# A change to a kernel

A Trainium2 kernel in raw Bass. Each change is traced through the code before it is run; then its result is given, and at the end why.

## The inputs

From the reference program:

~~~python
D_MODEL = 1024
BATCH = 1
SEQ = 512
DEPTH = 1
CHUNK = 64
Q_BLOCK = 128
EPS = 1e-6
NEG_INF = -1e30
MLA_HEADS = 8
MLA_Q_RANK = 384
MLA_KV_RANK = 256
MLA_NOPE_DIM = 64
MLA_ROPE_DIM = 32
MLA_V_DIM = 64
ROPE_BASE = 10000.0
SWA_Q_HEADS = 16
SWA_KV_HEADS = 2
SWA_GROUP = SWA_Q_HEADS // SWA_KV_HEADS
SWA_HEAD_DIM = 64
SWA_WINDOW = 128
SWA_WINDOW_CHUNKS = SWA_WINDOW // CHUNK
REL_BUCKETS = 32
REL_MAX_DIST = 128
D_FF = 2816
N_BRANCHES = 2
IN_SIZES = (MLA_Q_RANK, MLA_KV_RANK, MLA_ROPE_DIM,
            SWA_Q_HEADS * SWA_HEAD_DIM, SWA_KV_HEADS * SWA_HEAD_DIM, SWA_KV_HEADS * SWA_HEAD_DIM)
D_IN = sum(IN_SIZES)
IN_SPLIT_POINTS = tuple(int(s) for s in np.cumsum(IN_SIZES)[:-1])
MLA_OUT = MLA_HEADS * MLA_V_DIM
SWA_OUT = SWA_Q_HEADS * SWA_HEAD_DIM
kernel_name = "chunk_causal_hybrid_mla_swa_block"
_drawn_inputs = setup_inputs
def setup_inputs(seed: int = 0) -> dict:
    key = jax.random.key(seed)
    ks = jax.random.split(key, 24)
    def dense(k, fan_in, fan_out):
        return jax.random.normal(k, (DEPTH, fan_in, fan_out), jnp.float32) * fan_in ** -0.5
    def gain(k, dim):
        return 1.0 + 0.01 * jax.random.normal(k, (DEPTH, dim), jnp.float32)
    return {
        "x": jax.random.normal(ks[0], (BATCH, SEQ, D_MODEL), jnp.float32),
        "ffn1_norm": gain(ks[1], D_MODEL),
        "ffn1_w1": dense(ks[2], D_MODEL, D_FF),
        "ffn1_w3": dense(ks[3], D_MODEL, D_FF),
        "ffn1_w2": dense(ks[4], D_FF, D_MODEL),
        "mix_norm": gain(ks[5], D_MODEL),
        "w_in": dense(ks[6], D_MODEL, D_IN),
        "mla_q_norm": gain(ks[7], MLA_Q_RANK),
        "mla_w_uq": dense(ks[8], MLA_Q_RANK, MLA_HEADS * (MLA_NOPE_DIM + MLA_ROPE_DIM)),
        "mla_kv_norm": gain(ks[9], MLA_KV_RANK),
        "mla_w_ukv": dense(ks[10], MLA_KV_RANK, MLA_HEADS * (MLA_NOPE_DIM + MLA_V_DIM)),
        "rel_table": 0.5 * jax.random.normal(ks[11], (REL_BUCKETS, SWA_Q_HEADS), jnp.float32),
        "swa_sinks": 0.5 * jax.random.normal(ks[12], (DEPTH, SWA_Q_HEADS), jnp.float32),
        "w_gate": dense(ks[13], D_MODEL, N_BRANCHES * D_MODEL),
        "w_o_mla": dense(ks[14], MLA_OUT, D_MODEL),
        "w_o_swa": dense(ks[15], SWA_OUT, D_MODEL),
        "w_out": dense(ks[16], D_MODEL, D_MODEL),
        "ffn2_norm": gain(ks[17], D_MODEL),
        "ffn2_w1": dense(ks[18], D_MODEL, D_FF),
        "ffn2_w3": dense(ks[19], D_MODEL, D_FF),
        "ffn2_w2": dense(ks[20], D_FF, D_MODEL),
        "final_norm": 1.0 + 0.01 * jax.random.normal(ks[21], (D_MODEL,), jnp.float32),
    }
def setup_inputs(seed=0):
    import zlib
    import numpy as np
    out = dict(_drawn_inputs(seed))
    spreads = {}
    factors = {'ffn1_norm': 8.0,
     'mix_norm': 8.0,
     'mla_q_norm': 22.916,
     'mla_kv_norm': 25.453,
     'swa_sinks': 8.0,
     'ffn2_norm': 47.033,
     'final_norm': 30.078,
     'rel_table': 3.924}
    for name, (base, spread) in spreads.items():
        noise = np.random.default_rng([zlib.crc32(name.encode()), seed]).standard_normal(out[name].shape)
        drawn = base * np.exp(spread * noise) if base else spread * noise
        out[name] = __import__('jax').numpy.asarray(drawn.astype(out[name].dtype))
    for name, factor in factors.items():
        out[name] = (out[name] * factor).astype(out[name].dtype)
    return out
~~~

## The kernel

This version passes the check below. Parts that the changes do not touch are left out, as marked.

~~~python
import concourse.bass as bass
from concourse import mybir
from contextlib import ExitStack
import numpy as np
D, S, FF = 1024, 512, 2816
P = 128
KD = D // P
EPS = 1e-6
CHUNK = 64
NC = S // CHUNK
TT = S // P
NEG = -1e30
QR, KVR, ROPE, NOPE, VD = 384, 256, 32, 64, 64
# ... lines 14 to 17 left out
BAND = 2 * CHUNK
NDIST = BAND + CHUNK - 1
PARTS = (8, 8, 6)
UNIT = 8 * P
LINE = 4 * S
STAGED, SPLIT = 4, 2
U_KS, U_VS, U_QS, U_FILL, U_OA, U_OB, U_OUT, U_MIX = 0, 1, 2, 10, 36, 40, 48, 56
G_QS, G_FILL, G_OA, G_OB, G_OUT, G_MIX = 2, 10, 49, 57, 65, 73
FFN_UNITS = 2 * sum(PARTS) + KD * len(PARTS)
MIX_U = MIX_G = FFN_UNITS
FFN2_U, FFN2_G = MIX_U + U_MIX, MIX_G + G_MIX
UNITS = FFN2_U + FFN_UNITS
LAST_F = PARTS[-1]
LAST_U, LAST_G = UNITS - KD, FFN2_G + FFN_UNITS - KD
HALF = S // 2
ROW_TILES, ROW_COLS = HALF // P, D // 2
# ... lines 34 to 45 left out
def fillers():
    plan = [halves("latent", 0) + [("latent", 1, 0)],
# ... lines 48 to 52 left out
            [("newton", 0, "kv"), ("scale", 0, "kv"), ("gate", 0, 1), ("round", 0, "kv"), ("latent", 4, 0)],
# ... lines 54 to 69 left out
    total, spent, at = sum(cost[p[0]] for p in todo), 0, 0
    for n in range(steps):
        plan.append([])
        while at < len(todo) and (spent + cost[todo[at][0]] / 2) * steps < total * (n + 1):
# ... lines 74 to 82 left out
def group_of(kind, t, part):
    if kind in ("latent", "gate"):
        return (kind, t) if part == 1 else None
    return (kind, part) if kind in ("sum", "kpe") else (kind, t) if kind in ("uk", "uv", "uq") else None
def numbers():
    pieces = [p for slot in fillers() for p in slot] + halves("gate", 2 * KD - 1)
    units, groups, ends = {}, {}, {}
    for piece in pieces:
        group, unit = group_of(*piece), unit_of(*piece[:2])
        if group:
            groups[group] = G_FILL + len(groups)
        if unit:
            units.setdefault(unit, U_FILL + len(units))
            ends[units[unit]] = piece, (groups[group] + 1 if group else None)
# ... lines 97 to 112 left out
def used_up(kind, t, part):
    unit = UNIT_AT.get(unit_of(kind, t))
    return unit if unit is not None and LAST_PIECE[unit][0] == (kind, t, part) else None
# ... lines 116 to 118 left out
def trunk_layer(nc, x_t, gains, final_row, ffn1_w1, ffn1_w3, ffn1_w2, ffn2_w1, ffn2_w3, ffn2_w2, w_in, w_kpe, w_uk,
# ... lines 120 to 124 left out
    with ExitStack() as ctx:
        def sb(name, shape, dt=f32, scope=ctx, align=32):
            return scope.enter_context(nc.sbuf_tensor(name, shape, dt, align_bytes=align))
        def sem(name):
            return ctx.enter_context(nc.semaphore(name))
# ... lines 130 to 135 left out
        idn = sb("idn", [P, P])
# ... lines 137 to 152 left out
        sq = sb("sq", [P, 2, S])
# ... lines 154 to 157 left out
        with ExitStack() as ffn:
            h_hi = sb("h_hi", [P, max(PARTS), S], f32r, ffn, align=LINE)
            h_lo = sb("h_lo", [P, max(PARTS), S], f32r, ffn, align=LINE)
            a_rms = sb("a_rms", [P, 2, S], f32, ffn)
            silu = sb("silu", [P, 2, S], f32, ffn)
            hid = sb("hid", [P, 2, S], f32, ffn)
            hot = sb("hot", [BUCKETS, NDIST], f32, ffn)
            rel = sb("rel", [BUCKETS, SH], f32, ffn)
            rel_rows = sb("rel_rows", [SH, NDIST], f32, ffn)
            end_hi = sb("end_hi", [P, KD, LAST_F * P], f32r, ffn, align=LINE)
# ... lines 168 to 176 stand in the diff
            lat_half = sb("lat_half", [P, S], f32, r)
            lat_hi = sb("lat_hi", [P, 5, S], f32r, r, align=LINE)
            lat_lo = sb("lat_lo", [P, 5, S], f32r, r, align=LINE)
        with ExitStack() as r:
            summed = sb("summed", [P, 2 * KD + 1, S], f32r, r, align=LINE)
        gates = sb("gates", [P, 2 * KD + 1, S], f32, mix)
# ... lines 183 to 202 left out
        bank = [ctx.enter_context(nc.psum_tensor(f"bank{b}", [P, S], f32)) for b in range(8)]
        O_BANK, S_BANK, T_BANK, RMS_BANK = 2, 4, 6, 6
# ... lines 205 to 210 left out
        def group_bank(n):
            return bank[(n + (BANK_TURN if n >= MIX_G + G_OA else 0)) % 4]
# ... lines 213 to 243 left out
        om_hi_done, om_ready = sem("om_hi_done"), sem("om_ready")
        head_hi_done, head_ready = sem("head_hi_done"), sem("head_ready")
        gate_tanh = sem("gate_tanh")
        sum_made, sum_hi_done, sum_ready = sem("sum_made"), sem("sum_hi_done"), sem("sum_ready")
        end_hi_done, end_lo_done = sem("end_hi_done"), sem("end_lo_done")
        end_ready, end_read, end_sq, end_acc, end_clear = (
# ... lines 250 to 256 stand in the diff
        NORM_TILES = (KD, KD, KVR // P, QR // P, KD)
        NORM_X1, NORM_MIX, NORM_KV, NORM_Q, NORM_X2 = range(5)
        sq_base = [sum(NORM_TILES[:n]) for n in range(6)]
        norm_width = (D, D, KVR, QR, D)
        summed_at = {NORM_X1: (ss_ready, 1), NORM_MIX: (ss_ready, 2), NORM_KV: (grp_ready, MIX_G + GROUP_AT["sum", "kv"] + 1),
                     NORM_Q: (grp_ready, MIX_G + GROUP_AT["sum", "q"] + 1), NORM_X2: (ss_ready, 3)}
# ... lines 263 to 266 left out
        EPS_PART = EPS * D / P
# ... lines 268 to 275 left out
        def loop(eng, n, body, first=0, last=0):
            for i in range(first):
                body(i)
            if n - last - first == 1:
                body(first)
            elif n - last > first:
                with eng.Fori(first, n - last) as i:
                    body(i)
            for i in range(n - last, n):
# ... lines 285 to 303 left out
        out_cols = out[0].rearrange("(k p c) -> k p c", k=KD, p=P)
        out_rows = out[1].rearrange("(t p d) -> t p d", t=ROW_TILES, p=P)
        y_rows = [v[:, :, :].rearrange("p a b -> p (a b)") for v in (a_rms, silu)]
        gain_row = bias[:, :, :, :].rearrange("p a b c -> p (a b c)")
        PIECE = D // 4
        def piece_cols(piece):
# ... lines 310 to 315 stand in the diff
        first_sq = [v[:, n, :] for v in (sq, a_rms, silu, hid) for n in range(2)]
        def first_cols(n):
            return slice(FIRST[n][0] * P, FIRST[n][1] * P)
        def first_split(u, n):
            return slice(u * UNIT + FIRST[n][0] * P, u * UNIT + FIRST[n][1] * P)
        def first_load(eng, u, n):
# ... lines 322 to 327 left out
        def _(sp):
# ... lines 329 to 352 left out
            def first_loads():
# ... lines 354 to 366 left out
                for to, of in ((one, ones), (idn, ident)):
# ... lines 368 to 412 left out
            sp.dma_start(gain_row, final_row.to_broadcast([P, D])).then_inc(row_in, 16)
# ... lines 414 to 417 left out
            for first, end in SENT:
                sp.wait_ge(out_made, end)
                sp.dma_start(out_cols[first:end].rearrange("k p c -> p k c"), x[:, first:end, 0:HALF])\
                    .then_inc(out_sent, 16)
            for j in range(ROW_TILES):
                for piece in range(2):
                    sp.wait_ge(row_made, 2 * j + piece + 1)
                    sp.dma_start(out_rows[j, :, piece_cols(piece)], y_rows[j][:, piece_cols(piece)])\
                        .then_inc(out_sent, 16)
            sp.wait_ge(out_sent, 16 * (len(SENT) + 3 * ROW_TILES))
        @block.gpsimd
        def _(pool):
# ... lines 430 to 435 left out
            def add_square(n, t, i=0):
# ... lines 437 to 440 left out
                pool.tensor_tensor(acc[:, n % 2, :], acc[:, n % 2, :], sq[:, s % 2, :], ALU.add)\
# ... lines 442 to 446 left out
            def ffn_program(fb, n, bring=None):
                if n is None:
                    pool.memset(acc_end[:, :], EPS_PART).then_inc(end_clear, 1)
                for p, nf in enumerate(PARTS):
# ... lines 451 to 484 left out
            def filler(kind, t, part):
                rope_rows = slice(NOPE, P)
                if kind == "latent" and part == 1:
                    n, first = (NORM_KV, 0) if t < 2 else (NORM_Q, 2)
# ... lines 489 to 517 left out
            for k in range(KD):
# ... lines 519 to 521 left out
                pool.tensor_tensor(acc_end[:, :], acc_end[:, :], sq_end[:, k % 2, :], ALU.add).then_inc(end_acc, 1)
        @block.scalar
        def _(act):
# ... lines 525 to 535 left out
            def square(n, src, t, i=0):
                s = sq_base[n] + t
                nc.scalar.activation(sq[:, s % 2, :], src, ACT.Square).then_inc(sq_done, 1)
            def square_free(n, t, i=0):
                wait_past(act, acc_done, sq_base[n] + t - 1 + 4 * i)
            def scale_hi(layer, t, i=0):
                k = 4 * i + t
                nc.scalar.activation(xg_hi[:, k, :], x[:, k, :], ACT.Copy,
                                     scale=gain[:, layer * KD + k, :]).then_inc(xg_hi_done, 1)
            def up_tile(u, g, f, j, i):
                split_hi(u + SPLIT, i)
                act.wait_ge(grp_read, g + 1 + 4 * i)
                nc.scalar.activation(silu[:, j, :], a_rms[:, j, :], ACT.Tanh, scale=0.5).then_inc(tanh_done, 1)
                split_hi(u + 1 + SPLIT, i)
                act.wait_ge(grp_read, g + 2 + 4 * i)
                nc.scalar.activation(h_hi[:, 2 * i + j, :], hid[:, j, :], ACT.Copy).then_inc(h_hi_done, 1)
# ... lines 552 to 569 left out
            def x_norm_root(n, ahead=()):
# ... lines 571 to 574 left out
                nc.scalar.activation(rms[:, :], bank[RMS_BANK][:, :], ACT.Ln, scale=1.0 / D).then_inc(x_log, 1)
                act.wait_ge(x_log, X_NORMS.index(n) + 1)
                nc.scalar.activation(rms[:, :], rms[:, :], ACT.Exp, scale=-0.5).then_inc(x_root, 1)
            def ffn_program(u, g, fb, of, n, layer):
                for p, nf in enumerate(PARTS):
# ... lines 580 to 582 left out
                    if p == 0:
# ... lines 584 to 589 left out
                        for j in range(2):
# ... lines 591 to 596 left out
                            nc.scalar.activation(h_hi[:, j, :], hid[:, j, :], ACT.Copy).then_inc(h_hi_done, 1)
# ... lines 598 to 625 left out
            for k in range(KD):
                if k == 1:
                    split_hi(2)
                nc.scalar.activation(first_sq[k], x[:, k, :], ACT.Square).then_inc(sq_done, 1)
# ... lines 630 to 632 left out
            def exponentials(n):
# ... lines 634 to 643 left out
                else:
                    i = m_step(n)[1]
                    keys = query_keys(i)
                    nc.scalar.activation(probs[:, n % 2, 0:keys], b[:, 0:keys], ACT.Exp, bias=nmax[:, n % 2, 0:1],
                                         scale=q_scale[:, i:i + 1], accum_out=den[:, n % 2, 0:1]).then_inc(exp_done, 1)
# ... lines 649 to 675 left out
            def filler(kind, t, part):
                if kind == "latent" and part == 1:
                    n, first = (NORM_KV, 0) if t < 2 else (NORM_Q, 2)
                    act.wait_ge(grp_read, g + GROUP_AT["latent", t] + 1)
                    square_free(n, t - first)
                    square(n, lat[:, t, :], t - first)
                    if t >= 2:
                        nc.scalar.activation(lat_hi[:, t, :], lat[:, t, :], ACT.Copy, scale=gain[:, 4 * KD + t, :])\
                            .then_inc(q_hi_done, 1)
                elif kind == "root" and part == "kv":
                    act.wait_ge(grp_read, g + GROUP_AT["sum", "kv"] + 1)
                    nc.scalar.activation(lat_root, lat_half[:, :], ACT.Ln, scale=-2.0).then_inc(lat_log, 1)
                    act.wait_ge(lat_log, 1)
                    nc.scalar.activation(lat_root, lat_root, ACT.Exp, scale=-0.5).then_inc(lat_rooted, 1)
                elif kind == "split":
                    split_hi(u + UNIT_AT[part, t])
# ... lines 692 to 699 left out
                elif kind == "round":
                    act.wait_ge(lat_scaled, 1)
                    for k in LATENT[part][1]:
# ... lines 703 to 725 left out
                elif kind == "tanh" or kind == "gate" and part == 1 and t >= EARLY_GATES:
                    act.wait_ge(grp_read, g + GROUP_AT["gate", t] + 1)
                    nc.scalar.activation(gate_at(t), gate_at(t), ACT.Tanh, scale=0.5).then_inc(gate_tanh, 1)
            def split_next(pieces):
                for piece in pieces:
                    if used_up(*piece) is not None and used_up(*piece) + SPLIT not in SPLIT_IN_SLOT:
                        split_hi(u + used_up(*piece) + SPLIT)
# ... lines 733 to 746 left out
            for n in range(STEPS):
# ... lines 748 to 754 left out
                for piece in PLAN[n + 1]:
                    if piece in AHEAD_OF_EXP:
                        filler(*piece)
# ... lines 758 to 766 left out
                for piece in PLAN[n]:
                    if piece[0] == "latent":
                        filler(*piece)
                for piece in PLAN[n + 1]:
                    if piece[0] != "latent" and piece not in AHEAD_OF_EXP:
                        filler(*piece)
# ... lines 773 to 791 left out
            loop(act, 2, ob_tiles, first=1)
# ... lines 793 to 796 left out
            nc.scalar.preload_act_table_set(LOG_EXP)
            for k in range(KD):
                if k + AHEAD < KD:
                    end_split(k + AHEAD)
                act.wait_ge(end_read, k + 1)
                if k >= 2:
                    act.wait_ge(end_acc, k - 1)
                nc.scalar.activation(sq_end[:, k % 2, :], x[:, k, 0:HALF], ACT.Square).then_inc(end_sq, 1)
                nc.scalar.activation(x[:, k, 0:HALF], x[:, k, 0:HALF], ACT.Copy, scale=gain[:, 3 * KD + k, :])\
                    .then_inc(out_scaled, 1)
            def root_end():
                act.wait_ge(end_summed, 1)
                nc.scalar.activation(rms[:, 0:HALF], bank[END_SUM][:, 0:HALF], ACT.Ln, scale=1.0 / D).then_inc(x_log, 1)
                act.wait_ge(x_log, len(X_NORMS) + 1)
                nc.scalar.activation(rms[:, 0:HALF], rms[:, 0:HALF], ACT.Exp, scale=-0.5).then_inc(end_root, 1)
            for j in range(ROW_TILES):
                for d in range(2):
# ... lines 814 to 829 stand in the diff
                act.wait_ge(row_scaled, j + 1)
                act.dma_start(out_rows[j, :, row_cols(0)], y_rows[j][:, row_cols(0)]).then_inc(out_sent, 16)
        @block.vector
        def _(dve):
            def end_split(k):
                dve.wait_ge(end_hi_done, k + 1)
                nc.vector.scalar_tensor_tensor(out=end_lo[:, k, :], in0=staged[:, (LAST_U + k) % STAGED, 0:LAST_F * P],
                                               scalar=0.25, in1=end_hi[:, k, :].bitcast(f32),
# ... lines 838 to 852 left out
            def variance(n, b, signal):
                dve.wait_ge(*summed_at[n])
                nc.vector.tensor_scalar(var[:, :], b[:, 0:TT], 1.0 / norm_width[n], EPS, ALU.mult, ALU.add)\
                    .then_inc(signal, 1)
            def query_scales():
# ... lines 858 to 868 left out
                done(nc.vector.scalar_tensor_tensor(out=rstd[:, :], in0=corr[:, :], scalar=1.5, in1=rstd[:, :],
                                                    op0=ALU.add, op1=ALU.mult))
# ... lines 871 to 873 left out
            def newton(r, sums, half_squared, step, done, signal):
                nc.vector.tensor_tensor(half_squared, r, r, ALU.mult).then_inc(step, 1)
                dve.wait_ge(step, 2 * done + 1)
                nc.vector.scalar_tensor_tensor(out=half_squared, in0=sums, scalar=-0.5 / D, in1=half_squared,
                                               op0=ALU.mult, op1=ALU.mult).then_inc(step, 1)
                dve.wait_ge(step, 2 * done + 2)
                nc.vector.scalar_tensor_tensor(out=r, in0=half_squared, scalar=1.5, in1=r, op0=ALU.add, op1=ALU.mult)\
# ... lines 881 to 890 left out
            def read_a(g, j, i):
                dve.wait_ge(grp_ready, g + 1 + 4 * i)
                nc.vector.tensor_tensor(a_rms[:, j, :], group_bank(g)[:, :], rms[:, :], ALU.mult).then_inc(grp_read, 1)
            def finish_silu(f, j, i):
                dve.wait_ge(tanh_done, f + 1 + 2 * i)
                nc.vector.scalar_tensor_tensor(out=silu[:, j, :], in0=silu[:, j, :], scalar=1.0, in1=a_rms[:, j, :],
                                               op0=ALU.add, op1=ALU.mult).then_inc(silu_step, 1)
                dve.wait_ge(silu_step, 2 * f + 1 + 4 * i)
                nc.vector.tensor_tensor(silu[:, j, :], silu[:, j, :], rms[:, :], ALU.mult).then_inc(silu_step, 1)
            def read_b(g, f, j, i):
# ... lines 901 to 903 left out
                nc.vector.tensor_tensor(hid[:, j, :], group_bank(g)[:, :], silu[:, j, :], ALU.mult).then_inc(grp_read, 1)
# ... lines 905 to 910 left out
            def down_tiles(u, g, factor, layer, i):
                for j in range(4):
                    k = 4 * i + j
                    dve.wait_ge(grp_ready, g + j + 1 + 4 * i)
                    nc.vector.scalar_tensor_tensor(out=x[:, k, :], in0=group_bank(g + j)[:, :], scalar=factor,
                                                   in1=x[:, k, :], op0=ALU.mult, op1=ALU.add).then_inc(grp_read, 1)
# ... lines 917 to 919 left out
            def ffn_program(u, g, fb, layer, n, bring=None):
                for p, nf in enumerate(PARTS):
# ... lines 922 to 946 left out
                    else:
                        loop(dve, nf // 2, up, last=1 if u + 2 * nf == LAST_U else 0)
# ... lines 949 to 1002 left out
            def scores(n):
# ... lines 1004 to 1011 left out
                if n < W_STEPS:
                    c, kv = n // 2, n % 2
                    tiles = b[:, :].rearrange("p (t k) -> p t k", t=4)
                    first = CHUNK if c == 0 else 0
# ... lines 1016 to 1060 left out
            def filler(kind, t, part):
# ... lines 1062 to 1068 left out
                elif kind == "sum" and part == "kv":
                    dve.wait_ge(grp_ready, g + gg + 1)
                    nc.vector.tensor_scalar(lat_half[:, :], filler_bank(gg)[:, :], -0.5 / KVR, -0.5 * EPS,
                                            ALU.mult, ALU.add).then_inc(grp_read, 1)
# ... lines 1073 to 1086 left out
                elif kind == "newton":
# ... lines 1088 to 1092 left out
                    nc.vector.scalar_tensor_tensor(out=lat_root, in0=root_sq[:, :], scalar=1.5, in1=lat_root,
                                                   op0=ALU.add, op1=ALU.mult).then_inc(lat_step, 1)
# ... lines 1095 to 1107 left out
                elif kind == "rest":
                    for k in LATENT[part][1]:
# ... lines 1110 to 1112 left out
                elif kind == "kpe" and part == 0:
# ... lines 1114 to 1135 left out
                elif kind == "gate" and part == 1:
# ... lines 1137 to 1142 left out
            def split_next(pieces):
                for piece in pieces:
                    if used_up(*piece) is not None and used_up(*piece) + SPLIT not in SPLIT_IN_SLOT:
                        split_lo(u + used_up(*piece) + SPLIT)
# ... lines 1147 to 1171 left out
            for piece in PLAN[0]:
                filler(*piece)
            for n in range(STEPS):
# ... lines 1175 to 1191 left out
                for piece in PLAN[n + 1]:
                    filler(*piece)
# ... lines 1194 to 1198 left out
            for d in range(KD):
# ... lines 1200 to 1205 left out
                nc.vector.scalar_tensor_tensor(out=gate_at(2 * d), in0=gate_at(2 * d), scalar=1.0,
                                               in1=group_bank(g + G_OA + d)[:, :], op0=ALU.add, op1=ALU.mult)\
# ... lines 1208 to 1210 left out
            def ob_tiles(i):
                for j in range(4):
# ... lines 1213 to 1216 left out
                    nc.vector.scalar_tensor_tensor(out=gate_at(2 * k + 1), in0=gate_at(2 * k + 1), scalar=1.0,
                                                   in1=group_bank(g + G_OB + j)[:, :], op0=ALU.add, op1=ALU.mult)\
# ... lines 1219 to 1221 left out
                    nc.vector.tensor_tensor(gsum[:, j % 2, :], gate_at(2 * k), gate_at(2 * k + 1), ALU.add)\
                        .then_inc(sum_made, 1)
            loop(dve, 2, ob_tiles, first=1)
# ... lines 1225 to 1228 left out
            for k in range(KD):
# ... lines 1230 to 1232 left out
                nc.vector.tensor_tensor(x[:, k, 0:HALF], group_bank(LAST_G + k)[:, 0:HALF], x[:, k, 0:HALF], ALU.add)\
                    .then_inc(end_read, 1)
            def finish_columns():
                dve.wait_ge(end_root, 1)
                newton(rms[:, 0:HALF], bank[END_SUM][:, 0:HALF], root_sq[:, 0:HALF], end_step, 0, end_rms)
                dve.wait_ge(out_scaled, KD)
                for k in range(KD):
                    nc.vector.tensor_tensor(x[:, k, 0:HALF], x[:, k, 0:HALF], rms[:, 0:HALF], ALU.mult)\
# ... lines 1241 to 1251 stand in the diff
                dve.wait_ge(row_root, j + 1)
                dve.wait_ge(row_step, 2 * j + 1)
                nc.vector.scalar_tensor_tensor(out=tok_half[:, one_col], in0=tok_root[:, one_col],
                                               scalar=tok_part[:, one_col], in1=tok_root[:, one_col],
                                               op0=ALU.mult, op1=ALU.mult).then_inc(row_step, 1)
                dve.wait_ge(row_step, 2 * j + 2)
                nc.vector.scalar_tensor_tensor(out=tok_rstd[:, one_col], in0=tok_half[:, one_col], scalar=1.5,
                                               in1=tok_root[:, one_col], op0=ALU.add, op1=ALU.mult)\
                    .then_inc(row_rstd, 1)
                dve.wait_ge(row_rstd, j + 1)
            dve.wait_ge(row_in, 16)
            for j in range(ROW_TILES):
                first, second = (group_bank(LAST_G + KD + 2 * j + d) for d in range(2))
                dve.wait_ge(row_ready, 2 * j + 1)
                nc.vector.tensor_tensor(y_rows[j][:, row_cols(0)], first[:, :], gain_row[:, row_cols(0)], ALU.mult)\
                    .then_inc(row_gained, 1)
                if j == 0:
                    finish_columns()
                dve.wait_ge(row_sq, 2 * j + 1)
                nc.vector.tensor_scalar(tok_part[:, j:j + 1], tok_sq[:, 2 * j:2 * j + 1], 1.0 / D, EPS,
                                        ALU.mult, ALU.add).then_inc(row_part, 1)
                token_root(j)
                for piece in range(2):
                    nc.vector.scalar_tensor_tensor(out=y_rows[j][:, piece_cols(piece)],
                                                   in0=second[:, piece * PIECE:(piece + 1) * PIECE],
                                                   scalar=tok_rstd[:, j:j + 1], in1=gain_row[:, piece_cols(piece)],
                                                   op0=ALU.mult, op1=ALU.mult).then_inc(row_made, 1)
        @block.tensor
        def _(pe):
            def three(o, w_cols, u, hi, lo, start, stop):
                wh, wl = w_hi[:, u % SPLIT, w_cols], w_lo[:, u % SPLIT, w_cols]
                nc.tensor.matmul(o, wh, hi, start=start, stop=False)
                nc.tensor.matmul(o, wh, lo, start=False, stop=False)
                return nc.tensor.matmul(o, wl, hi, start=False, stop=stop)
            def unit_ready(u, i=0):
                pe.wait_ge(lo_done, u + 1 + 4 * i)
            def bank_free(g, i=0):
                wait_past(pe, grp_read, g - 3 + 4 * i)
                return group_bank(g)
            def product(u, g, src, nk, i=0, arrive=None):
                unit_ready(u, i)
                o = bank_free(g, i)[:, :]
                for k in range(nk):
                    if arrive:
                        pe.wait_ge(arrive[0], arrive[1] + k + 1)
                    last = three(o, slice(k * P, (k + 1) * P), u, *src(k), k == 0, k == nk - 1)
                last.then_inc(grp_ready, 1)
            def pair_product(u, g, src, nk, i=0, arrive=None):
                for half in range(2):
                    for j in range(2):
# ... lines 1302 to 1304 left out
                        for k in range(half * nk // 2, (half + 1) * nk // 2):
                            if arrive and j == 0:
                                pe.wait_ge(arrive[0], arrive[1] + k + 1)
                            last = three(group_bank(g + j)[:, :], slice(k * P, (k + 1) * P), u + j, *src(k),
                                         k == 0, k == nk - 1)
                        if half == 1:
                            last.then_inc(grp_ready, 1)
            def from_x(k):
                return xg_hi[:, k, :], xg_lo[:, k, :]
            def from_hidden(k):
                return h_hi[:, k, :], h_lo[:, k, :]
# ... lines 1316 to 1329 left out
            def sum_squares(n, b, signal):
                pe.wait_ge(acc_done, sq_base[n + 1])
                for t in range(TT):
                    last = nc.tensor.matmul(b[:, t:t + 1], acc[:, n % 2, norm_rows(t)], ones_32[:, 0:1],
                                            start=True, stop=True)
                last.then_inc(signal, 1)
            def ffn_program(u, g, fb, layer, n, bring=None):
                for p, nf in enumerate(PARTS):
# ... lines 1338 to 1368 left out
            def first_pair():
                for pair in range(KD // 2):
                    for j in range(2):
# ... lines 1372 to 1380 left out
                        for k in (2 * pair, 2 * pair + 1):
# ... lines 1382 to 1389 left out
                            last = nc.tensor.matmul(bank[j][:, :], first_wlo[:, cols], xg_hi[:, k, :],
                                                    start=False, stop=k == KD - 1)
                        if pair == KD // 2 - 1:
                            last.then_inc(grp_ready, 1)
# ... lines 1394 to 1398 left out
            def band_scores(c):
# ... lines 1400 to 1405 left out
                for pair in range(SG // 2):
                    for kv in range(SKV):
                        rows = slice(kv * SD, (kv + 1) * SD)
                        last = nc.tensor.matmul(bank[S_BANK + kv][:, pair * BAND:(pair + 1) * BAND],
                                                qs[rows, pair, c, :, :].rearrange("p a b -> p (a b)"),
                                                ks[rows, c * CHUNK:c * CHUNK + BAND], start=True, stop=True)
                        if pair == SG // 2 - 1:
                            last.then_inc(s_ready, 1)
# ... lines 1414 to 1435 left out
            for w in range(U_QS, U_FILL):
                product(u + w, g + w, from_x, KD)
                if w == 3:
                    pe.wait_ge(grp_read, g + U_VS + 1)
                    pe.wait_ge(rel_copied, 1)
                    for c in range(NC):
                        last = nc.tensor.transpose(bank[S_BANK + c // 4][:, (c % 4) * P:(c % 4 + 1) * P],
                                                   vs_t[:, c * CHUNK:c * CHUNK + BAND], idn[:, :])
                    last.then_inc(vband_banked, 1)
            def transposes(n):
# ... lines 1446 to 1452 left out
                for t in range(4 if n < W_STEPS else m_step(n)[1] + 1):
                    last = nc.tensor.transpose(b[:, t * P:(t + 1) * P], probs[:, n % 2, t * P:(t + 1) * P], idn[:, :])
                last.then_inc(t_ready, 1)
# ... lines 1456 to 1483 left out
            def half_product(uu, r, half):
# ... lines 1485 to 1487 left out
                for k in range(4 * half, 4 * half + 4):
                    last = three(filler_bank(r)[:, :], slice(k * P, (k + 1) * P), uu, *from_x(k), k == 0, k == KD - 1)
                if half == 1:
                    last.then_inc(grp_ready, 1)
            def filler(kind, t, part):
                gg = GROUP_AT.get((kind, t) if kind in ("latent", "gate") else group_of(kind, t, part))
                if kind == "latent":
                    half_product(u + UNIT_AT[kind, t], gg, part)
                elif kind == "kpe" and part == 0:
                    o = next_bank(gg)
                    pe.wait_ge(kpe_weights, 1)
                    for turn in range(2):
                        for c in range(P // ROPE):
                            k = 2 * c + turn
                            last = nc.tensor.matmul(o[c * ROPE:(c + 1) * ROPE, :], rot[:, k * ROPE:(k + 1) * ROPE],
                                                    x[:, k, :], start=turn == 0, stop=turn == 1)
                    last.then_inc(grp_ready, 1)
                elif kind == "kpe":
                    o = next_bank(gg)
                    pe.wait_ge(rot_lo_done, 1)
                    for of in range(2):
                        last = nc.tensor.matmul(o[:, :], query_lo[:, 4, 0:P], query_lo[:, 2 + of, :], start=of == 0,
                                                stop=of == 1)
                    last.then_inc(grp_ready, 1)
                elif kind == "gate":
                    half_product(u + UNIT_AT[kind, t], gg, part)
                elif kind == "sum" and part == "kv":
# ... lines 1515 to 1519 left out
                elif kind == "sum":
                    sum_squares(LATENT[part][0], next_bank(gg), grp_ready)
                elif kind == "uk":
# ... lines 1523 to 1526 left out
                    for k in range(2):
                        last = three(o, slice((2 * t + k) * P, (2 * t + k + 1) * P), uu, *latent(k),
                                     k == 0, k == 1)
                    last.then_inc(grp_ready, 1)
                elif kind == "uv":
# ... lines 1532 to 1534 left out
                    for k in range(2):
# ... lines 1536 to 1539 left out
                        last = nc.tensor.matmul(o, cl, vh, start=False, stop=k == 1)
                    last.then_inc(grp_ready, 1)
                elif kind == "uq":
# ... lines 1543 to 1546 left out
                    for k in range(3):
                        tile = t % 2 * 3 + k
                        last = three(o, slice(tile * P, (tile + 1) * P), uu, *latent(2 + k),
                                     k == 0, k == 2)
                    last.then_inc(grp_ready, 1)
            filler(*PLAN[0][0])
            band_scores(0)
            for piece in PLAN[0][1:]:
                filler(*piece)
            for n in range(STEPS):
# ... lines 1557 to 1569 left out
                for piece in PLAN[n + 1]:
                    filler(*piece)
# ... lines 1572 to 1575 left out
            for d in range(KD):
# ... lines 1577 to 1581 left out
                for k in range(4):
                    tile = d % 2 * 4 + k
                    last = three(o, slice(tile * P, (tile + 1) * P), uu, om[:, 0, k, :], om[:, 1, k, :], k == 0, k == 3)
                last.then_inc(grp_ready, 1)
# ... lines 1586 to 1598 left out
            def end_product(k, tiles=range(LAST_F)):
                o = group_bank(LAST_G + k)[:, 0:HALF]
                if tiles[0] == 0:
                    pe.wait_ge(lo_done, LAST_U + k + 1)
                    if k < 4:
                        pe.wait_ge(grp_read, LAST_G - 3 + k)
                    else:
                        pe.wait_ge(end_read, k - 3)
                for f in tiles:
                    if k == 0:
                        pe.wait_ge(h_ready, 2 * sum(PARTS) - LAST_F + f + 1)
                    w_cols = slice(f * P, (f + 1) * P)
                    hi, lo = h_hi[:, f, 0:HALF], h_lo[:, f, 0:HALF]
                    nc.tensor.matmul(o, end_hi[:, k, w_cols], hi, start=f == 0, stop=False)
                    nc.tensor.matmul(o, end_hi[:, k, w_cols], lo, start=False, stop=False)
                    last = nc.tensor.matmul(o, end_lo[:, k, w_cols], hi, start=False, stop=f == LAST_F - 1)
                if tiles[-1] == LAST_F - 1:
                    last.then_inc(end_ready, 1)
            def row_product(j, d):
# ... lines 1618 to 1634 stand in the diff
                end_product(k, range(LAST_F - 1, LAST_F))
            for k in range(2, KD):
                end_product(k)
            pe.wait_ge(grp_read, LAST_G - 2 * LAST_F)
            row_product(0, 0)
            pe.wait_ge(end_acc, KD)
# ... lines 1641 to 1667 left out
def lay_out(a):
# ... lines 1669 to 1678 left out
    q_cols = w_in[:, q0:k0].reshape(D, SH, SD)[:, heads].reshape(D, SH * SD)
# ... lines 1680 to 1684 left out
    for at, v in ((Q_ROPE, uq_rope), (Q_NOPE, uq_nope)):
        for n, t in enumerate(at):
# ... lines 1687 to 1691 left out
    gate = tiles(a["w_gate"][0]).reshape(2, KD, P, D).transpose(1, 0, 2, 3)
    oa = tiles(a["w_o_mla"][0]).reshape(4, 2, P, 4 * P).transpose(0, 2, 1, 3)
    ob = a["w_o_swa"][0].reshape(SH, SD, D)[heads].reshape(SH * SD, D)
# ... lines 1695 to 1698 left out
    out = dict(x_t=a["x"][0].T.reshape(KD, P, S), gains=gains, final_row=a["final_norm"].reshape(1, D))
    for n in (1, 2):
        for w in ("w1", "w3", "w2"):
            out[f"ffn{n}_{w}"] = tiles(a[f"ffn{n}_{w}"][0])
    for w in ("w1", "w3"):
        first = out[f"ffn1_{w}"].copy()
        first[0] = first[0].reshape(P, 2, UNIT // 2).transpose(1, 0, 2).reshape(P, UNIT)
        out[f"ffn1_{w}"] = first
    out.update(w_in=tiles(big), w_kpe=kpe.reshape(KD, P, ROPE).transpose(1, 0, 2).reshape(P, -1),
               w_uk=uk.transpose(1, 0, 2).reshape(P, -1), w_uv=uv.reshape(P, -1), w_uq=uq.reshape(3, P, 6 * P),
               w_gate=gate.reshape(16, P, D), w_oa=oa.reshape(4, P, UNIT), w_ob=tiles(ob), w_out=tiles(a["w_out"][0]),
# ... lines 1710 to 1712 left out
def kernel(**inputs):
# ... lines 1714 to 1721 left out
    args["out"] = nc.dram_tensor("out", (2, S * D // 2), mybir.dt.float32, kind="ExternalOutput").ap()
# ... lines 1723 to 1725 left out
    return np.concatenate([y[0].reshape(D, S // 2).T, y[1].reshape(S // 2, D)])[None]
~~~

## The check

Each version is built for the chip and then run in the instruction-level simulator with its race detector on. The run must end, and the outputs must be finite and agree with the reference within bounds. A version can fail by a data race, a semaphore race, a deadlock, NaN or inf, wrong values, a read of memory that it has not written, or a refusal by the build. The simulator fills memory that was never written with NaN and refuses most reads of bytes that still belong to an earlier tile.

## Change 1, to the kernel above

~~~diff
--- before.py
+++ after.py
@@ -168,9 +168,9 @@
             end_lo = sb("end_lo", [P, KD, LAST_F * P], f32r, ffn, align=LINE)
             sq_end = sb("sq_end", [P, 2, HALF], f32, ffn)
             acc_end = sb("acc_end", [P, HALF], f32, ffn)
-            tok_sq, tok_part, tok_var, tok_log, tok_root, tok_half, tok_rstd = (
-                sb(n, [P, 2 * ROW_TILES], f32, ffn) for n in
-                ("tok_sq", "tok_part", "tok_var", "tok_log", "tok_root", "tok_half", "tok_rstd"))
+            tok_sq, tok_part, tok_var, tok_root, tok_half, tok_rstd = (
+                sb(n, [P, 2 * ROW_TILES + 1], f32, ffn) for n in
+                ("tok_sq", "tok_part", "tok_var", "tok_root", "tok_half", "tok_rstd"))
         mix = ctx
         with ExitStack() as r:
             lat = sb("lat", [P, 5, S], f32, r)
@@ -250,7 +250,7 @@
             sem("end_ready"), sem("end_read"), sem("end_sq"), sem("end_acc"), sem("end_clear"))
         end_summed, end_root, end_step, end_rms = sem("end_summed"), sem("end_root"), sem("end_step"), sem("end_rms")
         row_in, row_ready, row_sq, row_gained = sem("row_in"), sem("row_ready"), sem("row_sq"), sem("row_gained")
-        row_part, row_var, row_log, row_root = sem("row_part"), sem("row_var"), sem("row_log"), sem("row_root")
+        row_part, row_var, row_root = sem("row_part"), sem("row_var"), sem("row_root")
         row_step, row_rstd = sem("row_step"), sem("row_rstd")
         row_made, row_scaled = sem("row_made"), sem("row_scaled")
         out_scaled, out_made, out_sent = sem("out_scaled"), sem("out_made"), sem("out_sent")
@@ -310,6 +310,8 @@
             return slice(D // 2 + piece * PIECE, D // 2 + (piece + 1) * PIECE)
         def row_cols(d):
             return slice(d * ROW_COLS, (d + 1) * ROW_COLS)
+        def row_pieces(q):
+            return ((0, 2), (2, 4)) if q == 2 * ROW_TILES - 1 else ((0, 4),)
         def row_tokens(j):
             return slice(HALF + j * P, HALF + (j + 1) * P)
         first_whi, first_wlo = (v[:, :, :].rearrange("p a b -> p (a b)") for v in (end_hi, end_lo))
@@ -814,16 +816,17 @@
                     q = 2 * j + d
                     if d == 0:
                         act.wait_ge(row_gained, j + 1)
-                    else:
-                        act.wait_ge(row_ready, q + 1)
-                    nc.scalar.activation(sq[:, d, :], group_bank(LAST_G + KD + q)[:, :], ACT.Square,
-                                         accum_out=tok_sq[:, q:q + 1]).then_inc(row_sq, 1)
+                    for n, (a, b) in enumerate(row_pieces(q)):
+                        if d == 1:
+                            act.wait_ge(row_ready, q + n + 1)
+                        nc.scalar.activation(sq[:, d, a * P:b * P], group_bank(LAST_G + KD + q)[:, a * P:b * P],
+                                             ACT.Square, accum_out=tok_sq[:, q + n:q + n + 1]).then_inc(row_sq, 1)
                     if q == 0:
                         root_end()
+                        nc.scalar.preload_act_table_set("abs_reciprocal_sqrt_and_small")
                 act.wait_ge(row_var, j + 1)
-                nc.scalar.activation(tok_log[:, j:j + 1], tok_var[:, j:j + 1], ACT.Ln).then_inc(row_log, 1)
-                act.wait_ge(row_log, j + 1)
-                nc.scalar.activation(tok_root[:, j:j + 1], tok_log[:, j:j + 1], ACT.Exp, scale=-0.5).then_inc(row_root, 1)
+                nc.scalar.activation(tok_root[:, j:j + 1], tok_var[:, j:j + 1], ACT.Abs_reciprocal_sqrt)\
+                    .then_inc(row_root, 1)
                 act.wait_ge(row_rstd, j + 1)
                 nc.scalar.activation(y_rows[j][:, row_cols(0)], y_rows[j][:, row_cols(0)], ACT.Copy,
                                      scale=tok_rstd[:, j:j + 1]).then_inc(row_scaled, 1)
@@ -1241,11 +1244,16 @@
                         .then_inc(out_made, 1)
             def token_root(j):
                 one_col = slice(j, j + 1)
-                dve.wait_ge(row_sq, 2 * j + 2)
-                dve.wait_ge(row_part, j + 1)
-                nc.vector.scalar_tensor_tensor(out=tok_var[:, one_col], in0=tok_sq[:, 2 * j + 1:2 * j + 2],
-                                               scalar=1.0 / D, in1=tok_part[:, one_col], op0=ALU.mult, op1=ALU.add)\
-                    .then_inc(row_var, 1)
+                pieces = len(row_pieces(2 * j + 1))
+                part = tok_part[:, one_col]
+                for n in range(pieces):
+                    total = tok_var[:, one_col] if n == pieces - 1 else tok_half[:, one_col]
+                    dve.wait_ge(row_sq, 2 * j + 2 + n)
+                    dve.wait_ge(row_part, j + 1 + n)
+                    nc.vector.scalar_tensor_tensor(out=total, in0=tok_sq[:, 2 * j + 1 + n:2 * j + 2 + n],
+                                                   scalar=1.0 / D, in1=part, op0=ALU.mult, op1=ALU.add)\
+                        .then_inc(row_var if n == pieces - 1 else row_part, 1)
+                    part = total
                 dve.wait_ge(row_var, j + 1)
                 nc.vector.tensor_scalar(tok_part[:, one_col], tok_var[:, one_col], -0.5, None, ALU.mult)\
                     .then_inc(row_step, 1)
@@ -1618,17 +1626,18 @@
                 q = 2 * j + d
                 o = group_bank(LAST_G + KD + q)
                 pe.wait_ge(end_read, KD + q - 3)
-                for c in range(4):
-                    nc.tensor.matmul(o[:, c * P:(c + 1) * P], x[:, 4 * d + c, row_tokens(j)], idn[:, :],
-                                     start=c == 0, stop=False, is_transpose=True)
                 y = o[:, :].rearrange("p (k c) -> p k c", k=4)
-                for f in range(LAST_F):
-                    hi, lo = h_hi[:, f, row_tokens(j)], h_lo[:, f, row_tokens(j)]
-                    wh, wl = (w[:, 4 * d:4 * d + 4, f * P:(f + 1) * P] for w in (end_hi, end_lo))
-                    nc.tensor.matmul(y, hi, wh, start=False, stop=False)
-                    nc.tensor.matmul(y, hi, wl, start=False, stop=False)
-                    last = nc.tensor.matmul(y, lo, wh, start=False, stop=f == LAST_F - 1)
-                last.then_inc(row_ready, 1)
+                for a, b in row_pieces(q):
+                    for c in range(a, b):
+                        nc.tensor.matmul(o[:, c * P:(c + 1) * P], x[:, 4 * d + c, row_tokens(j)], idn[:, :],
+                                         start=c == a, stop=False, is_transpose=True)
+                    for f in range(LAST_F):
+                        hi, lo = h_hi[:, f, row_tokens(j)], h_lo[:, f, row_tokens(j)]
+                        wh, wl = (w[:, 4 * d + a:4 * d + b, f * P:(f + 1) * P] for w in (end_hi, end_lo))
+                        nc.tensor.matmul(y[:, a:b, :], hi, wh, start=False, stop=False)
+                        nc.tensor.matmul(y[:, a:b, :], hi, wl, start=False, stop=False)
+                        last = nc.tensor.matmul(y[:, a:b, :], lo, wh, start=False, stop=f == LAST_F - 1)
+                    last.then_inc(row_ready, 1)
             for k in range(2):
                 end_product(k, range(LAST_F - 1))
             for k in range(2):
~~~

### Trace

1. The diff, hunk by hunk.
- Allocations: `tok_log` goes, and the six remaining `tok_*` buffers grow from 4 to 5 columns.
- Semaphores: `row_log` goes.
- `row_pieces(q)` is new: two column-tile ranges for q = 3, one otherwise.
- Scalar: Square is issued per piece, with `accum_out` at `q + n`. A table preload follows `root_end()`. Ln and Exp become one `Abs_reciprocal_sqrt`.
- Vector: `token_root` sums per piece through `tok_half`, counting `row_part` and `row_var`.
- Tensor: `row_product` writes each piece into `group_bank(LAST_G + KD + q)` and increments `row_ready` per piece.

2. Constants. HALF = 256, so ROW_TILES = 2 and `2 * ROW_TILES - 1` = 3. The values of q are 0, 1, 2, 3. Only q = 3 splits, into (0, 2) and (2, 4), columns 0:256 and 256:512. Those columns are one 2 KiB bank of 512 fp32 words.

3. Sizes and names. The highest `tok_sq` index is q + n = 4, and the slice 4:5 lies in 5 columns. Six buffers of 5 fp32 columns take 120 bytes against seven of 4 at 112 before padding, so space is essentially unchanged. The printed users of `tok_log` and `row_log` are both removed.

4. Does `row_part` still count correctly? For j = 0 the `tensor_scalar` brings it to 1. `token_root(0)` has one piece and waits `row_sq` >= 2 and `row_part` >= 1, then writes `tok_var` and brings `row_var` to 1. For j = 1 the `tensor_scalar` brings `row_part` to 2. Piece 0 waits `row_sq` >= 4 and `row_part` >= 2, writes `tok_half[:, 1:2]` and brings it to 3. Piece 1 waits `row_sq` >= 5 and `row_part` >= 3, reads `tok_half`, writes `tok_var` and brings `row_var` to 2. All increments of each semaphore come from one engine, and each wait asks for the full count. The read after write inside Vector is covered by the semaphore.

5. Can the reuse of `tok_half` or `tok_part` collide? After piece 1, `dve.wait_ge(row_var, j + 1)` holds until the reader of both has finished. The rewrite of `tok_part[:, 1:2]` follows that wait. The rewrite of `tok_half[:, 1:2]` comes still later, behind `row_step` >= 3. Both overwrites are ordered.

6. Counts of `row_ready`. q = 0, 1, 2 give 1, 2, 3, and q = 3 gives 4 and then 5. Scalar waits 2 at q = 1. At q = 3 it waits 4 and then 5. Vector waits 1 and 3 before its first-half reads. No wait is starved, and no deadlock appears.

7. Accumulation bits in the q = 3 bank. In piece 0 the transpose at c = 0 starts the bank, c = 1 follows without start, and 6 rounds of three matmuls add onto columns 0:256. In piece 1 the transpose at c = 2 has `start=True`. By the Trainium skill's PSUM page this clears the bits of the whole bank and not the data. Piece 0 needs no further accumulation by then, so its sums survive. The fp32 transpose sets bits on its own columns, so the later matmuls add. Shapes: `y[:, 0:2, :]` is 128 by 2 by 128, and `wh` over `4 * d + a:4 * d + b` is also 128 by 2 by 128. The values are right if nothing disturbs them.

8. The new root. `root_end()` issues Ln and Exp before the preload, so they do not follow the new table. After it, only Square, Copy and `Abs_reciprocal_sqrt` appear in the printed lines. The input is a mean square plus EPS, which is positive, and the Newton step corrects the result once: `tok_half` = root² · (-0.5 var), then (tok_half + 1.5) · root. The set's membership is not shown, and no fault follows from the printed lines.

9. What may run beside the early Square at q = 3? Tensor issues the last matmul of (0, 2), whose `then_inc(row_ready, 1)` makes 4. With no wait between, it issues transposes c = 2 and c = 3 and then 18 matmuls into `y[:, 2:4, :]`, the same tensor and the same bank. Scalar passes `act.wait_ge(row_ready, 4)` and reads `group_bank(LAST_G + KD + 3)[:, 0:256]`. The bytes are disjoint, but the bank and all four partition quadrants are shared.

10. Is there an order that keeps the two apart? The only Tensor wait in `row_product` is `pe.wait_ge(end_read, KD + q - 3)`, which is 8 at q = 3 and stands before piece 0. Nothing on Tensor waits for `row_sq` between the pieces. On Scalar, `row_gained` >= 2 was met at q = 2 and depends only on `row_ready` 3. The wait for 5 comes after the first Square has been issued. So Scalar's read and Tensor's piece 1 writes have no path between them. The Trainium skill's PSUM page says that a TensorE write with a ScalarE read in one bank and quadrant raises a collision even at disjoint columns, and that guarding must be by bank.

11. Did the old form have this exposure? There the single increment followed the last matmul into the bank, so Scalar's Square started after all of Tensor's writes. The `row_gained` wait at d = 0 likewise keeps Scalar off the bank while Vector reads it. The split removes that bank separation at q = 3 alone. Vector's reads of `second` at j = 1 come after `row_sq` 5 and are clear.

12. Weighing. Semaphore counts, sizes, bits and the Newton arithmetic hold. The remaining fault is the unordered sharing of one PSUM bank by Tensor writes of columns 256:512 and the Scalar read of columns 0:256. How far they overlap depends on Scalar's lateness, but no line orders them. The forecast is a bank conflict reported as a data race, with some chance that the detector compares bytes only.

Verdict before the run: it fails with a data race (chance of passing: 21 in 100).

### Result

The version failed with a data race.

~~~text
PsumBankConflict: PSUM bank conflict (core 0): Activation READ(bank1) and the earlier PE WRITE(bank1) both use PSUM bank 1, partitions 0-31, and nothing orders them: the earlier instruction is PE instruction #5019 and engine Activation is only synchronized with PE instructions through #5000.
Prior Instruction I-8895 :  PE Matmult out=[dt.float32@bank1_set+256:[[512, 128], [1, 256]]] in=[dt.float32r@end_lo_set+5248:[[6144, 128], [768, 2], [1, 128]], dt.float32r@h_hi_set+2944:[[4096, 128], [1, 128]]] start_tensor_calc=False stop_tensor_calc=False tile_size=(128, 128) tile_position=(0, 0) 
Current Instruction I-2882 : ACT Activation wait:S[row_ready]>=4 out=[dt.float32@sq_set+512:[[1024, 128], [1, 256]], dt.float32@tok_sq_set+3:[[5, 128], [1, 1]]] in=[dt.float32@bank1_set:[[512, 128], [1, 256]], 0, 1, 0] func=ActivationFunctionType.Square  update:S[row_sq]++1
~~~

## Trying a fix

Steps 9 and 10 already found this fault. In the message, Scalar's `Square` at `row_ready` >= 4 reads bank1 columns 0:256, while PE #5019 writes columns 256:512 and Scalar is synchronized only through #5000. A repair must give the second piece its own bank, ordered after that bank's readers.

~~~diff
--- before.py
+++ after.py
@@ -820,5 +820,5 @@
                         if d == 1:
                             act.wait_ge(row_ready, q + n + 1)
-                        nc.scalar.activation(sq[:, d, a * P:b * P], group_bank(LAST_G + KD + q)[:, a * P:b * P],
+                        nc.scalar.activation(sq[:, d, a * P:b * P], group_bank(LAST_G + KD + q + n)[:, a * P:b * P],
                                              ACT.Square, accum_out=tok_sq[:, q + n:q + n + 1]).then_inc(row_sq, 1)
                     if q == 0:
@@ -1270,5 +1270,6 @@
             dve.wait_ge(row_in, 16)
             for j in range(ROW_TILES):
-                first, second = (group_bank(LAST_G + KD + 2 * j + d) for d in range(2))
+                first = group_bank(LAST_G + KD + 2 * j)
+                turn = len(row_pieces(2 * j + 1)) - 1
                 dve.wait_ge(row_ready, 2 * j + 1)
                 nc.vector.tensor_tensor(y_rows[j][:, row_cols(0)], first[:, :], gain_row[:, row_cols(0)], ALU.mult)\
@@ -1282,5 +1283,6 @@
                 for piece in range(2):
                     nc.vector.scalar_tensor_tensor(out=y_rows[j][:, piece_cols(piece)],
-                                                   in0=second[:, piece * PIECE:(piece + 1) * PIECE],
+                                                   in0=group_bank(LAST_G + KD + 2 * j + 1 + piece * turn)[
+                                                       :, piece * PIECE:(piece + 1) * PIECE],
                                                    scalar=tok_rstd[:, j:j + 1], in1=gain_row[:, piece_cols(piece)],
                                                    op0=ALU.mult, op1=ALU.mult).then_inc(row_made, 1)
@@ -1625,8 +1627,10 @@
             def row_product(j, d):
                 q = 2 * j + d
-                o = group_bank(LAST_G + KD + q)
                 pe.wait_ge(end_read, KD + q - 3)
-                y = o[:, :].rearrange("p (k c) -> p k c", k=4)
-                for a, b in row_pieces(q):
+                for n, (a, b) in enumerate(row_pieces(q)):
+                    if n:
+                        pe.wait_ge(row_sq, q + n - 3)
+                    o = group_bank(LAST_G + KD + q + n)
+                    y = o[:, :].rearrange("p (k c) -> p k c", k=4)
                     for c in range(a, b):
                         nc.tensor.matmul(o[:, c * P:(c + 1) * P], x[:, 4 * d + c, row_tokens(j)], idn[:, :],
~~~

The second piece moves to bank 2, which q = 0 used. Its readers were Vector, then Scalar behind `row_gained` >= 1, so `row_sq` >= 1 covers both before Tensor writes. That Square needs only the earlier product, so no cycle arises. Scalar and Vector follow to the new bank. The remaining risk is a left-out user of bank 2, such as `END_SUM`, though likely it lies outside banks 0 to 3, or a root error that the conflict hid. Chance of passing: 86 in 100.

The patched version passed the check.

The run confirms the separate bank and the guard `pe.wait_ge(row_sq, q + n - 3)`; the patched version was not run on a chip. The patch cures the fault and keeps the early Square, giving up only a free start of piece 1. "That Square needs only the earlier product" is false: it also waits for `row_gained`, which Vector raises after `row_in` >= 16. "A repair must give the second piece its own bank" is too strong: a Tensor wait for `row_sq` >= 4 before piece 1 would also order the two accesses in the shared bank. The place of `END_SUM` remained a guess at left-out lines.

## Why change 1 failed

The deciding rule is the Trainium skill's PSUM page: two engines are kept apart by bank × quadrant, not by address. Before the change, `row_ready` rose once per bank, after the last write to it, and that protected the Square.

A chip would be harmed too where the accesses overlap: the same page reports the collision error and wrong read data even for disjoint columns.

The trace in hindsight. The trace's forecast was right, and steps 9 and 10 decided it. Step 10 has one false clause: "depends only on `row_ready` 3". The second `row_gained` increment also follows, on the Vector queue, `finish_columns()` and `token_root(0)`, hence waits such as `end_root` >= 1, `row_sq` >= 2 and `row_root` >= 1. None of them waits for piece 1, so the conclusion stands. In step 5, "the reader of both" is inexact: piece 0 reads `tok_part` and piece 1 reads `tok_half`; the wait for `row_var` still covers the two, since piece 1 itself waits for `row_part` >= 3. The result settles the doubt in step 12: the detector checks banks, not bytes alone. The table-set membership left open in step 8 is untouched by the repair; the patched version keeps the preload and `Abs_reciprocal_sqrt` and passes, so they are likely sound in the simulator.

To carry over. When a change signals part of a PSUM bank as ready so that another engine can read early, check that the Tensor engine writes nothing more into that bank × quadrant until the read is done; disjoint columns do not separate them.
